# A change to a kernel

A Trainium2 kernel in raw Bass. Each change is traced through the code before it is run; then its result is given, and at the end why.

## The inputs

From the reference program:

~~~python
D_MODEL = 1024
BATCH = 1
SEQ = 256
DEPTH = 2
DEC_BATCH = 8
DEC_SEQ = 8
PAST_LEN = 2048
PAGE_SIZE = 128
D_MIX = D_MODEL
D_ATTN = D_MIX // 2
D_HG = D_MIX // 4
D_CONV = D_MIX - D_ATTN - D_HG
HEAD_DIM = 64
N_HEADS = D_ATTN // HEAD_DIM
N_KV_HEADS = 2
D_KV = N_KV_HEADS * HEAD_DIM
WINDOW = 128
ROPE_THETA = 10000.0
HG_DV = 64
HG_HEADS = D_HG // HG_DV
HG_DK = 64
D_FORGET = HG_HEADS * HG_DK
HG_CHUNK = 64
CONV_WIDTH = 3
D_IN = D_ATTN + 2 * D_KV + 2 * D_FORGET + 2 * D_HG + 3 * D_CONV
D_FF = 2816
FFN_RES_WEIGHT = 0.5
N_SUB = 3
RMS_EPS = 1e-6
NEG_BIG = -1e30
kernel_name = 'hymba_hgrn2_swa_conv_macaron_step'
F32 = jnp.float32
_drawn_inputs = setup_inputs
def setup_inputs(seed: int = 0) -> dict:
    key = jax.random.key(seed)
    ks = jax.random.split(key, 24)
    def nrm(k, shape, s):
        return jax.random.normal(k, shape, F32) * s
    win_buf = min(WINDOW, PAST_LEN)
    return {
        'x_prompt': nrm(ks[0], (BATCH, SEQ, D_MODEL), 1.0),
        'x_sample': nrm(ks[1], (DEC_BATCH, DEC_SEQ, D_MODEL), 1.0),
        'cache_k_win': nrm(ks[2], (DEPTH, DEC_BATCH, win_buf, N_KV_HEADS, HEAD_DIM), 1.0),
        'cache_v_win': nrm(ks[3], (DEPTH, DEC_BATCH, win_buf, N_KV_HEADS, HEAD_DIM), 1.0),
        'state_hgrn': nrm(ks[4], (DEPTH, DEC_BATCH, HG_HEADS, HG_DK, HG_DV), 0.5),
        'state_conv': nrm(ks[5], (DEPTH, DEC_BATCH, CONV_WIDTH - 1, D_CONV), 1.0),
        'c_prompt': nrm(ks[6], (BATCH, D_MODEL), 1.0),
        'c_sample': nrm(ks[7], (DEC_BATCH, D_MODEL), 1.0),
        'ada_w': nrm(ks[8], (DEPTH, D_MODEL, N_SUB * 3 * D_MODEL), 0.5 * D_MODEL ** -0.5),
        'ada_b': nrm(ks[9], (DEPTH, N_SUB * 3 * D_MODEL), 0.01),
        'norm_pre': 1.0 + nrm(ks[10], (DEPTH, N_SUB, D_MODEL), 0.05),
        'norm_post': 1.0 + nrm(ks[11], (DEPTH, N_SUB, D_MODEL), 0.05),
        'ffn_w_in': nrm(ks[12], (DEPTH, 2, D_MODEL, 2 * D_FF), D_MODEL ** -0.5),
        'ffn_w_out': nrm(ks[13], (DEPTH, 2, D_FF, D_MODEL), D_FF ** -0.5),
        'mix_w_in': nrm(ks[14], (DEPTH, D_MODEL, D_IN), D_MODEL ** -0.5),
        'mix_w_out': nrm(ks[15], (DEPTH, D_MIX, D_MODEL), D_MIX ** -0.5),
        'attn_sinks': nrm(ks[16], (DEPTH, N_HEADS), 0.5),
        'hgrn_lower_bounds': nrm(ks[17], (DEPTH, D_FORGET), 0.5),
        'hgrn_gnorm': 1.0 + nrm(ks[18], (DEPTH, HG_DV), 0.05),
        'conv_w': nrm(ks[19], (DEPTH, CONV_WIDTH, D_CONV), CONV_WIDTH ** -0.5),
    }
def setup_inputs(seed=0):
    import zlib
    import numpy as np
    out = dict(_drawn_inputs(seed))
    spreads = {}
    factors = {}
    for name, (base, spread) in spreads.items():
        noise = np.random.default_rng([zlib.crc32(name.encode()), seed]).standard_normal(out[name].shape)
        drawn = base * np.exp(spread * noise) if base else spread * noise
        out[name] = __import__('jax').numpy.asarray(drawn.astype(out[name].dtype))
    for name, factor in factors.items():
        out[name] = (out[name] * factor).astype(out[name].dtype)
    return out
~~~

## The kernel

This version passes the check below. Parts that the changes do not touch are left out, as marked.

~~~python
from contextlib import ExitStack
import numpy as np
import concourse.bass as bass
from concourse import mybir
F32 = mybir.dt.float32
F32R = mybir.dt.float32r
ACT = mybir.ActivationFunctionType
ALU = mybir.AluOpType
AX = mybir.AxisListType
P = 128
D = 1024
KT = D // P
DEPTH = 2
TP, NB, TS = 256, 8, 8
T = TP + NB * TS
NS = 1 + NB
DFF = 2816
FT = DFF // P
# ... lines 19 to 26 left out
IT_IN, IT_OUT, IT_MI, IT_MO = 11, 4, 5, 2
# ... lines 28 to 35 left out
START = 8
UNITS = 36
U_A, U_B, U_C = 0, 12, 24
# ... lines 39 to 45 left out
C_ID, C_ROT, C_ONE, C_BD, C_SEL = 0, 128, 256, 384, 512
# ... lines 47 to 51 left out
C_SQ = C_GR + NL * CH
C_RS = C_SQ + NB
NC_ = C_RS + T
# ... lines 55 to 62 stand in the diff
    i = np.arange(P)
    c[i, C_ID + i] = 1
    lo = i % HD < HD // 2
# ... lines 66 to 99 left out
def trunk(nc, A, O):
    ctx = ExitStack()
    with ctx:
        def sb(name, shape, dt=F32):
            return ctx.enter_context(nc.sbuf_tensor(name, shape, dt))
        def sem(name):
            return ctx.enter_context(nc.semaphore(name))
        x = sb("x", [P, KT, T])
        y = sb("y", [P, KT, T])
        sq = sb("sq", [P, KT, T])
        hmh = sb("hmh", [P, KT, T], F32R)
        hml = sb("hml", [P, KT, T], F32R)
# ... lines 112 to 114 left out
        ada = sb("ada", [P, 2, 1024])
        cst = sb("cst", [P, NC_])
        par2 = sb("par2", [P, DEPTH, NR])
        par = sb("par", [P, NR])
# ... lines 119 to 123 left out
        cT = sb("cT", [P, KT, 32])
        adp = sb("adp", [P, 256])
        mod = [sb(f"mod{g}", [P, 24, NS]) for g in "ABC"]
        rt = sb("rt", [P, T])
        rst = sb("rst", [P, T])
        rst2 = sb("rst2", [P, T])
        acc = sb("acc", [P, T])
        dec = sb("dec", [P, 2, 12])
# ... lines 132 to 140 left out
        big = sb("big", [P, 4920])
        PS = ctx.enter_context(nc.psum_tensor("PS", [P, 8, 512], F32))
        sg = y[:, 0:2, :]
        hf = y[:, 2:4, :]
        yf = y[:, :, :].rearrange("p a b -> p (a b)")
        sf = sq[:, :, :].rearrange("p a b -> p (a b)")
# ... lines 147 to 152 stand in the diff
        LV = big[:, 0:3840].rearrange("p (l a t) -> p l (a t)", l=6, a=2)
        DS = big[:, 0:1024].rearrange("p (c a v) -> p c a v", c=4, a=2)
        vm = big[0:64, 1024:3072].rearrange("p (h b v) -> p h b v", h=4, b=NB)
# ... lines 156 to 166 left out
        ones = cst[:, C_ONE:C_ONE + P]
# ... lines 168 to 171 left out
        mskp = cst[:, C_MP:C_MP + 256]
        msks = cst[:, C_MS:C_MS + 384].rearrange("p (g k) -> p g k", g=2)
        gram = cst[:, C_GR:C_GR + NL * CH]
# ... lines 175 to 180 stand in the diff
        s_used = [sem(f"s_used{i}") for i in (0, 1)]
        s_ada = [sem(f"s_ada{i}") for i in (0, 1)]
        s_part = sem("s_part")
        s_adp = sem("s_adp")
        s_adt = sem("s_adt")
        s_mod = sem("s_mod")
        s_c = sem("s_c")
        s_gread = sem("s_gread")
        s_uread = sem("s_uread")
# ... lines 190 to 195 stand in the diff
        s_pr = sem("s_pr")
        s_x = sem("s_x")
        s_xs = sem("s_xs")
        s_sqx = sem("s_sqx")
        s_xst = sem("s_xst")
        s_r = sem("s_r")
# ... lines 202 to 207 stand in the diff
        s_out = sem("s_out")
        s_st = sem("s_st")
        s_ach = sem("s_ach")
        s_dch = sem("s_dch")
        s_pch = sem("s_pch")
        s_held = sem("s_held")
        s_pch2 = sem("s_pch2")
# ... lines 215 to 221 stand in the diff
        MIN_ = A["m_in"].rearrange("l u p n -> (l u) p n")
        MOUT = A["m_out"].rearrange("l u p n -> (l u) p n")
        ADA = A["ada_w"].rearrange("l u p n -> (l u) p n")
        class Chain:
# ... lines 226 to 229 left out
                ins.then_inc(self.s, 1)
                return self.base + self.n
            def wait(self, value):
# ... lines 233 to 249 stand in the diff
                    sp.dma_start(ada[:, half, :], src[:, 1024 * half:1024 * (half + 1)]).then_inc(s_ada[half], 16)
            def weights(g, slot, src, width):
                sp.wait_ge(s_hi[slot], g + 1)
                sp.wait_ge(s_lo[slot], g + 1)
                sp.dma_start(raw[:, slot, 0:width], src).then_inc(s_raw[slot], 16)
# ... lines 255 to 260 left out
            def ffn_out(l, f, off, uoff):
                with sp.Fori(0, IT_OUT) as it:
                    for slot in (0, 1):
# ... lines 264 to 271 stand in the diff
                for it in range(IT_MI):
                    for slot in (0, 1):
                        weights(l * ITS + OFF_MI + it, slot, MIN_[l * 2 * IT_MI + it * 2 + slot], W_IN)
                    conditioning(START + l * UNITS + U_B + 4 + it, ADA[l * UNITS + U_B + 4 + it])
                    if it == 0:
                        sp.wait_ge(s_used[1], l * ITS + OFF_MI + 1)
                        sp.dma_start(kc[:, :, 0:WIN], A["k"][l]).then_inc(s_cache, 16)
                        sp.dma_start(vc[:], A["v"][l]).then_inc(s_cache, 16)
                        sp.dma_start(s0[:], A["s"][l]).then_inc(s_cache, 16)
                for it in range(IT_MO):
                    for slot in (0, 1):
                        weights(l * ITS + OFF_MO + it, slot, MOUT[l * 2 * IT_MO + it * 2 + slot], W_IN)
                    if it == 0:
                        conditioning(START + l * UNITS + U_B + 9, ADA[l * UNITS + U_B + 9])
# ... lines 286 to 292 stand in the diff
        @block.tensor
        def _(pe):
            mm = nc.tensor.matmul
            def mm3(out, slot, col, rhi, rlo, first, last):
                hi, lo = WHI[:, slot, col:col + P], WLO[:, slot, col:col + P]
# ... lines 298 to 312 stand in the diff
                pe.wait_ge(s_mod, u + 1)
                for i in (0, 1):
                    last = mm(PS[:, 7, 16 * i:16 * i + NS], adp[:, i * P:(i + 1) * P], sel, start=True, stop=True)
                last.then_inc(s_adt, 1)
# ... lines 317 to 327 stand in the diff
                    pe.wait_ge(s_sqx, KT * n + k + 1)
                    last = mm(PS[:, 5, 0:T], ones, sq[:, k, :], start=(k == 0), stop=(k == KT - 1))
                last.then_inc(s_xst, 1)
            def y_stats(n):
                pe.wait_ge(s_acc, 4 * n + 5)
                mm(PS[:, 4, 0:T], ones, acc[:], start=True, stop=True).then_inc(s_pst, 1)
            def ffn_in(l, f, off, uoff):
# ... lines 335 to 354 stand in the diff
                    if uoff is not None:
                        partial(START + l * UNITS + uoff + it)
# ... lines 357 to 362 stand in the diff
                                last = mm3(PS[:, 4 + t, 0:T], slot, i * 256 + t * P, hh[:, k, :], hl[:, k, :],
                                           k == 0, k == FT - 1)
                        last.then_inc(s_used[slot], 1)
# ... lines 366 to 374 left out
            def recurrence(l):
# ... lines 376 to 379 left out
                for h in range(4):
                    a, e = h // 2, h % 2
                    rows = slice(64 * e, 64 * e + 64)
                    for cp in range(3):
                        bank = 2 + n % 4
# ... lines 385 to 410 left out
                last.then_inc(ev["ds"], 1)
                pe.wait_ge(ev["dss"], l + 1)
                pe.wait_ge(ev["at"], 12 * (l + 1))
# ... lines 414 to 447 left out
            def attention(l):
# ... lines 449 to 471 left out
                last.then_inc(ev["sc"], 1)
# ... lines 473 to 517 left out
                for n in (0, 1):
                    rows = slice(64 * n, 64 * n + 64)
                    mm(PS[rows, 2, 0:256], va[0:64, 2, rows], PN[:, 256 * n:256 * (n + 1)], start=True, stop=True)
                    for b in range(NB):
                        c0 = (b // 4) * P + 32 * (b % 4)
                        last = mm(PS[rows, 2, c0:c0 + 32], vc[:, b, rows], PC[:, 256 * n + c0:256 * n + c0 + 32],
# ... lines 524 to 532 stand in the diff
                ffn_in(l, 0, OFF_F0I, U_A)
# ... lines 534 to 545 stand in the diff
                    pair(1, 2)
                    summed(START + l * UNITS + U_B + 4 + it)
                recurrence(l)
                attention(l)
                for it in range(IT_MO):
                    g = l * ITS + OFF_MO + it
                    u = START + l * UNITS + U_B + 10 + it
                    if it == 0:
                        partial(u - 1)
                        summed(u - 1)
                        pe.wait_ge(ev["mixl"], 3 * (l + 1))
                    else:
                        pe.wait_ge(s_sqp, 12 * l + 6)
                    split_ready(0, g)
                    pair(0, 0)
                    partial(u)
                    split_ready(1, g)
                    if it == 1:
                        pe.wait_ge(s_sqp, 12 * l + 7)
                    pair(1, 2)
                    summed(u)
                y_stats(3 * l + 1)
                x_stats(3 * l + 2)
                ffn_in(l, 1, OFF_F1I, U_C)
                ffn_out(l, 1, OFF_F1O, None)
                y_stats(3 * l + 2)
        @block.scalar
        def _(act):
            a_ = nc.scalar.activation
            ch = Chain(act, s_ach, ACT_CHAIN)
            def hi_split(slot, g, width):
                act.wait_ge(s_raw[slot], 16 * (g + 1))
                act.wait_ge(s_used[slot], g + 1)
                a_(WHI[:, slot, 0:width], raw[:, slot, 0:width], ACT.Copy).then_inc(s_hi[slot], 1)
            def ada_copy(u):
                act.wait_ge(s_part, u + 2)
                act.wait_ge(s_adt, u + 1)
                a_(adp[:], PS[:, 6, 0:256], ACT.Copy).then_inc(s_adp, 1)
# ... lines 584 to 589 left out
            def rms(bank, out, done, scale, ready, value):
                act.wait_ge(ready, value)
# ... lines 592 to 612 stand in the diff
                ada_copy(u0)
                def body(it, width):
                    g = l * ITS + off + it
                    i = (2 * l + f) * IT_IN + it
                    act.wait_ge(s_used[0], g + 2)
                    act.wait_ge(s_uread, i + 1)
                    a_(sg, PS[:, 0:2, 0:T], ACT.Silu).then_inc(s_gread, 1)
                    hi_split(0, g + 1, width)
                    ada_copy(u0 + 1 + it)
                    hi_split(1, g + 1, width)
                    act.wait_ge(s_uread, i + 2)
                    a_(hh[:, bass.ds(it * 2, 2), :], hf, ACT.Copy).then_inc(s_hh, 1)
# ... lines 625 to 627 left out
            def ffn_out(l, f, off, uoff, n):
                def body(it, width):
                    g = l * ITS + off + it
                    if width:
                        hi_split(0, g + 1, width)
                    if uoff is not None:
                        ada_copy(START + l * UNITS + uoff + it)
                    act.wait_ge(s_used[1], g + 2)
                    squares(bass.ds(it * 2, 2), 4, 4 * n + it).then_inc(s_sqp, 1)
                    if width:
                        hi_split(1, g + 1, width)
# ... lines 639 to 641 left out
            def recurrence(l):
# ... lines 643 to 648 left out
                a_(vtok[0:64, 2, :], PS[0:64, 1, 0:256], ACT.Copy).then_inc(ev["it"], 1)
# ... lines 650 to 660 left out
                a_(ktok[0:64, 2, :], PS[0:64, 1, 0:256], ACT.Copy).then_inc(ev["kt"], 1)
# ... lines 662 to 664 left out
                a_(o4[:, :, 1:4:2, :], PS[:, 3, 0:4 * CH].rearrange("p (a c t) -> p a c t", a=2, c=2),
                   ACT.Copy).then_inc(ev["oev"], 1)
                act.wait_ge(ev["oev"], 2 * (l + 1))
                a_(z[:, Z_I:Z_I + 2, :], z[:, Z_Q:Z_Q + 2, :], ACT.Square).then_inc(ev["osq"], 1)
# ... lines 669 to 672 left out
                a_(hmh[:, 4:6, :], z[:, Z_Q:Z_Q + 2, :], ACT.Copy).then_inc(ev["oh"], 1)
            def attention(l):
                act.wait_ge(ev["vtp"], l + 1)
                a_(va[:, 0:2, :], PS[:, 5, 0:256], ACT.Copy)
                a_(va[0:64, 2, :], PS[0:64, 5, 256:384], ACT.Copy).then_inc(ev["vt"], 1)
# ... lines 678 to 683 left out
                last.then_inc(ev["exd"], 1)
# ... lines 685 to 690 left out
                last.then_inc(ev["exd"], 1)
                act.wait_ge(ev["pt"], 3 * l + 1)
                a_(PT[:, 0:2, :], PS[:, 2:4, :], ACT.Copy).then_inc(ev["ptd"], 1)
                act.wait_ge(ev["pv"], 3 * l + 1)
                a_(hmh[:, 0:4, 0:P], PS[:, 4, :].rearrange("p (a t) -> p a t", a=4), ACT.Copy).then_inc(ev["pvd"], 1)
                act.wait_ge(ev["pt"], 3 * l + 2)
                a_(PT[:, :, :], PS[:, 0:4, :], ACT.Copy).then_inc(ev["ptd"], 1)
                act.wait_ge(ev["pv"], 3 * l + 2)
                a_(hmh[:, 0:4, P:TP], PS[:, 5, :].rearrange("p (a t) -> p a t", a=4), ACT.Copy).then_inc(ev["pvd"], 1)
                act.wait_ge(ev["pt"], 3 * l + 3)
                a_(PC, PS[:, 0, :], ACT.Copy)
                a_(PN, PS[0:64, 1, :], ACT.Copy).then_inc(ev["ptd"], 1)
                act.wait_ge(ev["pv"], 3 * l + 3)
                for a in range(4):
                    last = a_(hmh[:, a, TP:T].rearrange("p (b t) -> p b t", t=TS),
                              PS[:, 2, 0:256].rearrange("p (b a t) -> p a b t", a=4, t=TS)[:, a], ACT.Copy)
# ... lines 707 to 721 stand in the diff
                    hi_split(slot, l * ITS, W_IN)
                exp_set()
                x_norm(3 * l, 2)
                ffn_in(l, 0, OFF_F0I, U_A)
                ffn_out(l, 0, OFF_F0O, U_B, 3 * l)
                exp_set()
                y_norm(3 * l)
                x_norm(3 * l + 1, 0)
                silu_set()
                for it in range(IT_MI):
                    g = l * ITS + OFF_MI + it
                    act.wait_ge(s_used[0], g + 2)
                    a_(z[:, 4 * it:4 * it + 2, :], PS[:, 0:2, 0:T],
                       ACT.Silu if 4 * it == Z_G else ACT.Copy).then_inc(s_za, 1)
# ... lines 736 to 740 left out
                for e in (0, 1):
                    act.dma_start(O["sp"][l, e], DS[64 * e:64 * e + 64, 3, :, 64 * e:64 * e + 64]).then_inc(s_st, 16)
# ... lines 743 to 746 left out
                act.dma_start(O["kp"][l], z[:, Z_K, P:TP]).then_inc(s_out, 16)
                act.dma_start(O["ks"][l], kc[:, :, TS:WIN + TS]).then_inc(s_out, 16)
                act.dma_start(O["vp"][l], va[:, 1, :]).then_inc(s_out, 16)
                act.dma_start(O["vs"][l, 0:WIN - TS], vc[TS:WIN, :, :]).then_inc(s_out, 16)
# ... lines 751 to 754 left out
                for it in range(IT_MO):
# ... lines 756 to 758 left out
                    squares(slice(4 * it, 4 * it + 2), 0, n).then_inc(s_sqp, 1)
                    hi_split(0, g + 1, W_IN)
                    ada_copy(START + l * UNITS + U_B + 10 + it)
                    act.wait_ge(s_used[1], g + 2)
                    squares(slice(4 * it + 2, 4 * it + 4), 2, n + 1).then_inc(s_sqp, 1)
                    hi_split(1, g + 1, W_IN)
                y_norm(3 * l + 1)
                x_norm(3 * l + 2, 1)
                act.wait_ge(s_out, 16 * 7 * (l + 1))
                ffn_in(l, 1, OFF_F1I, U_C)
                ffn_out(l, 1, OFF_F1O, None, 3 * l + 2)
                exp_set()
                y_norm(3 * l + 2)
                assert ch.n == ACT_CHAIN, ch.n
        @block.vector
        def _(dve):
            v = nc.vector
            tt, ts, stt = v.tensor_tensor, v.tensor_scalar, v.scalar_tensor_tensor
            ch = Chain(dve, s_dch, DVE_CHAIN)
            def lo_split(slot, g, width):
                dve.wait_ge(s_hi[slot], g + 2)
                tt(WLO[:, slot, 0:width], raw[:, slot, 0:width], WHI[:, slot, 0:width].bitcast(F32),
                   ALU.subtract).then_inc(s_lo[slot], 1)
            def mod_out(u, m, j, bias):
                dve.wait_ge(s_adt, u + 2)
                src = PS[:, 7, 0:32].rearrange("p (i s) -> p i s", i=2)[:, :, 0:NS]
                tt(mod[m][:, bass.ds(j, 2), :], src, bias.unsqueeze(2).to_broadcast([P, 2, NS]), ALU.add)\
                    .then_inc(s_mod, 1)
            def ready(u):
                dve.wait_ge(s_mod, u + 2)
            def group_bias(m, j):
                return par[:, bass.ds(R_AB + 24 * m + j, 2)]
            def gate_ready(m, sub, weight):
# ... lines 792 to 833 stand in the diff
                                          ALU.mult, ALU.mult))
                term(0)
                for k in range(KT):
                    if k + 1 < KT:
                        term(k + 1)
# ... lines 839 to 845 stand in the diff
                tt(acc[:], acc[:], sq[:, 1, :], ALU.add).then_inc(s_acc, 1)
            def ffn_in(l, f, off, uoff, m):
                u0 = START + l * UNITS + uoff
                mod_out(u0, m, 0, group_bias(m, 0))
                def body(it, width):
                    g = l * ITS + off + it
                    i = (2 * l + f) * IT_IN + it
                    lo_split(0, g + 1, width)
                    dve.wait_ge(s_used[1], g + 2)
                    dve.wait_ge(s_gread, i + 2)
                    dve.wait_ge(s_hl, i + 1)
                    tt(hf, sg, PS[:, 2:4, 0:T], ALU.mult).then_inc(s_uread, 1)
                    mod_out(u0 + 1 + it, m, 2 * it + 2, group_bias(m, 2 * it + 2))
                    lo_split(1, g + 1, width)
                    dve.wait_ge(s_hh, i + 1)
                    dve.wait_ge(s_uread, i + 2)
                    tt(hl[:, bass.ds(it * 2, 2), :], hf, hh[:, bass.ds(it * 2, 2), :].bitcast(F32),
                       ALU.subtract).then_inc(s_hl, 1)
                with dve.Fori(0, IT_IN - 1) as it:
                    body(it, W_IN)
                body(IT_IN - 1, W_OUT)
# ... lines 867 to 872 stand in the diff
                    g = l * ITS + off + it
                    if width:
                        lo_split(0, g + 1, width)
                    if uoff is not None:
                        mod_out(START + l * UNITS + uoff + it, 1, 2 * it, group_bias(1, 2 * it))
                    if width:
                        lo_split(1, g + 1, width)
                    add_squares(4 * n + it)
# ... lines 881 to 883 left out
            def recurrence(l):
# ... lines 885 to 899 left out
                for s in (0, 1):
# ... lines 901 to 907 left out
                    stt(w, w, -1.0, w, ALU.mult, ALU.min).then_inc(ev["d0"], 1)
# ... lines 909 to 928 left out
                tt(zf1, zf1, kk, ALU.mult).then_inc(ev["kh"], 1)
                n = 0
                for h in range(4):
                    for cp in range(3):
                        rows, w = (slice(0, P), NL) if cp < 2 else (slice(0, 64), NLS)
                        dve.wait_ge(ev["gr"], 12 * l + n + 1)
                        tt(am[rows, 0:w * CH], PS[rows, 2 + n % 4, 0:w * CH], gram[rows, 0:w * CH],
                           ALU.mult).then_inc(ev["am"], 1)
                        dve.wait_ge(ev["am"], 12 * l + n + 1)
                        v.tensor_reduce(AT[rows, h, cp, :], am[rows, 0:w * CH].rearrange("p (i t) -> p t i", t=CH),
                                        AX.X, ALU.add).then_inc(ev["at"], 1)
                        n += 1
                        dve.wait_ge(ev["at"], 12 * l + n)
                dve.wait_ge(ev["ds"], l + 1)
# ... lines 943 to 975 left out
                tt(zo, zo, z[:, Z_G:Z_G + 2, :], ALU.mult).then_inc(ev["og"], 1)
                dve.wait_ge(ev["oh"], l + 1)
                dve.wait_ge(ev["og"], l + 1)
                tt(hml[:, 4:6, :], zo, hmh[:, 4:6, :].bitcast(F32), ALU.subtract).then_inc(ev["mixl"], 1)
            def attention(l):
# ... lines 981 to 983 left out
                dve.wait_ge(ev["pc"], l + 1)
# ... lines 985 to 995 left out
                dve.wait_ge(ev["sc"], l + 1)
# ... lines 997 to 1013 left out
                dve.wait_ge(ev["exd"], 2 * l + 1)
                ch.link(v.reciprocal(den[:, 0:16], den[:, 0:16]))
                tt(SC0[:, :, 0:P], SC0[:, :, 0:P], den[:, 0:8].unsqueeze(2).to_broadcast([P, 8, P]),
                   ALU.mult).then_inc(ev["exn"], 1)
                tt(SC1[:, :, 0:256], SC1[:, :, 0:256], den[:, 8:16].unsqueeze(2).to_broadcast([P, 8, 256]),
                   ALU.mult).then_inc(ev["ssd"], 1)
                dve.wait_ge(ev["exd"], 2 * l + 2)
                ch.link(v.reciprocal(den[:, 16:20], den[:, 16:20]))
                s3 = SS.rearrange("p n g k -> p (n g) k")[:, :, 0:192]
                tt(s3, s3, den[:, 16:20].unsqueeze(2).to_broadcast([P, 4, 192]), ALU.mult).then_inc(ev["sexn"], 1)
# ... lines 1024 to 1027 left out
                dve.wait_ge(ev["pvd"], 3 * l + 3)
                tt(seq(hml[:, 0:4, :]), PS[:, 2, 0:256].rearrange("p (b a t) -> p a b t", a=4, t=TS),
                   seq(hmh[:, 0:4, :].bitcast(F32)), ALU.subtract).then_inc(ev["mixl"], 1)
# ... lines 1031 to 1039 stand in the diff
                ch2.link(tt(lbt[:, 2, :], lbt[:, 2, :], lb2[:, d, :], ALU.max))
            tt(lbt[:, 0:DEPTH, :], lb2[:], lbt[:, 2:3, :].to_broadcast([P, DEPTH, 2]), ALU.subtract)\
                .then_inc(ev["lbd"], 1)
            dve.wait_ge(ev["lbe"], 1)
# ... lines 1044 to 1047 left out
            ch2.link(tt(lbt[:, 0:DEPTH, :], lbt[:, 0:DEPTH, :], lbt[:, 3:4, :].to_broadcast([P, DEPTH, 2]), ALU.mult))
            ch2.link(v.tensor_copy(lbt[:, 2, :], lbt[:, 0, :]))
            for d in range(DEPTH):
# ... lines 1051 to 1058 stand in the diff
                    lo_split(slot, l * ITS, W_IN)
# ... lines 1060 to 1071 stand in the diff
                    dve.wait_ge(s_used[1], g + 2)
                    v.tensor_copy(z[:, 4 * it + 2:4 * it + 4, :], PS[:, 2:4, 0:T]).then_inc(s_zd, 1)
                    mod_out(START + l * UNITS + U_B + 4 + it, 1, 8 + 2 * it, group_bias(1, 8 + 2 * it))
                    lo_split(1, g + 1, W_IN)
                dve.wait_ge(s_zd, 5 * l + 6)
# ... lines 1077 to 1084 stand in the diff
                    n = 12 * l + 4 + 2 * it
                    lo_split(0, g + 1, W_IN)
                    add_squares(n)
# ... lines 1088 to 1096 stand in the diff
                assert ch.n == DVE_CHAIN, ch.n
        @block.gpsimd
        def _(pool):
            g_ = nc.gpsimd
            tt = g_.tensor_tensor
            ch = Chain(pool, s_pch, POOL_CHAIN)
# ... lines 1103 to 1109 stand in the diff
                    return t[:, :, TP + 2:SEG].rearrange("p a (b w) -> p a b w", w=TS + 2)[:, :, :, start:start + width]
                def seqs(t):
                    return t[:, :, TP:T].rearrange("p a (b t) -> p a b t", t=TS)
# ... lines 1113 to 1121 left out
                for j in range(3):
# ... lines 1123 to 1126 left out
                               ALU.mult))
                    if j:
                        ch.link(tt(zc, zc, zh, ALU.add))
# ... lines 1130 to 1140 stand in the diff
    def cols(a):
        a = a.reshape(*a.shape[:-1], a.shape[-1] // P, P)
        return np.moveaxis(a, (-1, -2), (0, 1))
# ... lines 1144 to 1157 left out
    at = 0
# ... lines 1159 to 1167 left out
    m_out = units(i["mix_w_out"][:, rows, :])
    ada = units(i["ada_w"])
    ada = np.concatenate([ada[:, 8:36], np.roll(ada[:, 0:8], -1, axis=0)], axis=1)
# ... lines 1171 to 1177 stand in the diff
    for n in range(NKV):
        par[:, :, R_SINKS + n] = i["attn_sinks"][:, n * NG + t]
    par[:, :, R_GN] = np.tile(i["hgrn_gnorm"], (1, 2))
# ... lines 1181 to 1207 left out
def kernel(**inputs):
# ... lines 1209 to 1212 left out
    A = {k: nc.dram_tensor("in_" + k, a.shape, F32, kind="ExternalInput").ap() for k, a in arrays.items()}
# ... lines 1214 to 1216 left out
    return tuple(np.ascontiguousarray(a) for a in returned({k: r["out_" + k] for k in OUTS}))
~~~

## The check

Each version is built for the chip and then run in the instruction-level simulator with its race detector on. The run must end, and the outputs must be finite and agree with the reference within bounds. A version can fail by a data race, a semaphore race, a deadlock, NaN or inf, wrong values, a read of memory that it has not written, or a refusal by the build. The simulator fills memory that was never written with NaN and refuses most reads of bytes that still belong to an earlier tile.

## Change 1, to the kernel above

~~~diff
--- before.py
+++ after.py
@@ -55,8 +55,9 @@
 R_AB, R_PRE, R_POST, R_SINK, R_SINKS, R_GN, R_CW = 0, 72, 96, 120, 128, 130, 131
 NR = 137
 ACT_CHAIN = 7
-DVE_CHAIN = 64
-POOL_CHAIN = 7
+DVE_CHAIN = 49
+POOL_CHAIN = 19
+SAMPLES_AT = 3
 SEG = TP + 2 + NB * (TS + 2)
 def constants():
     c = np.zeros((P, NC_), np.float32)
@@ -147,6 +148,9 @@
         kk, bb, eb = yf[:, 0:640], yf[:, 640:1280], yf[:, 1280:1920]
         am = yf[:, 1920:1920 + NL * CH]
         it_, kt_, at_ = (sf[:, n * 768:(n + 1) * 768] for n in range(3))
+        zfl = z[:, :, :].rearrange("p a b -> p (a b)")
+        first = [zfl[:, 0:2048], zfl[:, 2048:4096], zfl[:, 4096:6144], big[:, 0:2048], big[:, 2048:4096],
+                 yf[:, 0:2048], ada[:, :, :].rearrange("p a b -> p (a b)"), zfl[:, 0:2048]]
         vtok = it_.rearrange("p (a b) -> p a b", a=3)
         ktok = kt_.rearrange("p (a b) -> p a b", a=3)
         AT = at_.rearrange("p (h c t) -> p h c t", h=4, c=3)
@@ -175,6 +179,8 @@
         seqm = cst[:, C_SQ:C_SQ + NB]
         rset = cst[:, C_RS:C_RS + T]
         s_load = sem("s_load")
+        s_xin = sem("s_xin")
+        s_first = [sem(f"s_first{i}") for i in range(START)]
         s_raw = [sem(f"s_raw{i}") for i in (0, 1)]
         s_hi = [sem(f"s_hi{i}") for i in (0, 1)]
         s_lo = [sem(f"s_lo{i}") for i in (0, 1)]
@@ -190,6 +196,7 @@
         s_hh = sem("s_hh")
         s_hl = sem("s_hl")
         s_sqp = sem("s_sqp")
+        s_sqd = sem("s_sqd")
         s_acc = sem("s_acc")
         s_acc0 = sem("s_acc0")
         s_pst = sem("s_pst")
@@ -202,6 +209,9 @@
         s_mt = sem("s_mt")
         s_hmh = sem("s_hmh")
         s_hml = sem("s_hml")
+        s_ms = sem("s_ms")
+        s_hms = sem("s_hms")
+        s_hls = sem("s_hls")
         s_za = sem("s_za")
         s_zd = sem("s_zd")
         s_cache = sem("s_cache")
@@ -215,7 +225,7 @@
         ev = {}
         for n in ("e f g b d0 e0 z0 ends eb kh0 kh itp it ktp kt gr am ds dss obk oev osq ost orr og oh "
                   "vm dsm s0n rot qk vtp vt sc scd ex exn pt ptd pv pvd ss ssd sex sexn spt sptd spv spvd "
-                  "cv cst mixl kvo exd at lbd lbe pc").split():
+                  "cv cst mixl kvo exd at lbd lbe pc gs d35 zl vtok dec").split():
             ev[n] = sem("e_" + n)
         WIN_ = A["w_in"].rearrange("l f u p n -> (l f u) p n")
         WOUT = A["w_out"].rearrange("l f u p n -> (l f u) p n")
@@ -233,17 +243,25 @@
                 self.eng.wait_ge(self.s, value)
             def link(self, ins):
                 self.wait(self.mark(ins))
+        def by_seq(t, k0):
+            return t[:, k0:k0 + KT, 1:NS].unsqueeze(3).to_broadcast([P, KT, NB, TS])
+        def seq(t):
+            return t[:, :, TP:T].rearrange("p k (b t) -> p k b t", t=TS)
         def hold(eng):
             eng.sem_inc(s_held, 1)
         block = ctx.enter_context(nc.Block())
         @block.sync
         def _(sp):
             sp.dma_start(cT[:, :, 0:NS], A["c"]).then_inc(s_load, 16)
-            sp.dma_start(cst[:], A["cst"]).then_inc(s_load, 16)
             sp.dma_start(par2[:], A["par"].rearrange("l p n -> p l n")).then_inc(s_load, 16)
             sp.dma_start(lb2[:], A["lb"]).then_inc(s_load, 16)
             sp.dma_start(cpv[:], A["cprev"]).then_inc(s_load, 16)
-            sp.dma_start(y[:], A["x"]).then_inc(s_load, 16)
+            sp.dma_start(cst[:], A["cst"]).then_inc(s_load, 16)
+            for u in range(START):
+                if u == START - 1:
+                    sp.dma_start(x[:], A["x"]).then_inc(s_xin, 16)
+                    sp.wait_ge(s_part, 2)
+                sp.dma_start(first[u], ADA[(DEPTH - 1) * UNITS + U_C + 4 + u]).then_inc(s_first[u], 16)
             def conditioning(u, src):
                 sp.wait_ge(s_part, u + 1)
                 for half in (0, 1):
@@ -264,8 +282,6 @@
                         weights(l * ITS + off + it, slot, WOUT[(l * 2 + f) * 2 * IT_OUT + it * 2 + slot], W_OUT)
                     if uoff is not None:
                         conditioning(START + l * UNITS + uoff + it, ADA[l * UNITS + uoff + it])
-            with sp.Fori(0, START) as u:
-                conditioning(u, ADA[(DEPTH - 1) * UNITS + U_C + 4 + u])
             with sp.Fori(0, DEPTH) as l:
                 ffn_in(l, 0, OFF_F0I, U_A)
                 ffn_out(l, 0, OFF_F0O, U_B)
@@ -286,7 +302,8 @@
                     conditioning(START + l * UNITS + U_B + 10 + it, ADA[l * UNITS + U_B + 10 + it])
                 ffn_in(l, 1, OFF_F1I, U_C)
                 ffn_out(l, 1, OFF_F1O, None)
-            sp.wait_ge(s_x, 8 * (3 * DEPTH + 1))
+            sp.wait_ge(s_x, KT * (3 * DEPTH + 1))
+            sp.wait_ge(s_xs, 3 * DEPTH + 1)
             sp.dma_start(O["x"], x[:]).then_inc(s_out, 16)
             sp.wait_ge(s_out, 16 * (1 + 7 * DEPTH))
             sp.wait_ge(s_st, 32 * DEPTH)
@@ -298,15 +315,19 @@
                 mm(out, hi, rhi, start=first, stop=False)
                 mm(out, hi, rlo, start=False, stop=False)
                 return mm(out, lo, rhi, start=False, stop=last)
-            def partial(u):
-                pe.wait_ge(s_ada[0], 16 * (u + 1))
-                pe.wait_ge(s_ada[1], 16 * (u + 1))
+            def partial(u, src=None):
+                if src is None:
+                    pe.wait_ge(s_ada[0], 16 * (u - START + 1))
+                    pe.wait_ge(s_ada[1], 16 * (u - START + 1))
+                    src = first[6]
+                else:
+                    pe.wait_ge(s_first[u], 16)
                 pe.wait_ge(s_adp, u + 1)
                 for i in (0, 1):
                     for j in range(4):
                         k = 2 * j + i
-                        last = mm(PS[32 * j:32 * j + 32, 6, 0:256], cT[:, k, :],
-                                  ada[:, k // 4, (k % 4) * 256:(k % 4 + 1) * 256], start=(i == 0), stop=(i == 1))
+                        last = mm(PS[32 * j:32 * j + 32, 6, 0:256], cT[:, k, :], src[:, k * 256:(k + 1) * 256],
+                                  start=(i == 0), stop=(i == 1))
                 last.then_inc(s_part, 1)
             def summed(u):
                 pe.wait_ge(s_adp, u + 2)
@@ -317,11 +338,17 @@
             def split_ready(slot, g):
                 pe.wait_ge(s_hi[slot], g + 2)
                 pe.wait_ge(s_lo[slot], g + 2)
-            def pair(slot, bank, tiles=KT):
+            def pair(slot, bank, norm=None, hook=None):
+                if norm is not None:
+                    pe.wait_ge(s_hls, norm + 1)
                 for t in (0, 1):
-                    for k in range(tiles):
+                    for k in range(KT):
+                        if norm is not None and t == 0:
+                            pe.wait_ge(s_hml, KT * norm + k + 1)
                         last = mm3(PS[:, bank + t, 0:T], slot, k * 256 + t * P, hmh[:, k, :], hml[:, k, :],
-                                   k == 0, k == tiles - 1)
+                                   k == 0, k == KT - 1)
+                        if hook:
+                            hook(t * KT + k)
                 last.then_inc(s_used[slot], 1)
             def x_stats(n):
                 for k in range(KT):
@@ -335,20 +362,22 @@
                 u0 = START + l * UNITS + uoff
                 partial(u0)
                 summed(u0)
-                pe.wait_ge(s_hml, (KT + 1) * (3 * l + 2 * f + 1))
-                hold(pe)
-                with pe.Fori(0, IT_IN) as it:
+                def body(it, n=None):
                     g = l * ITS + off + it
                     split_ready(0, g)
                     pe.wait_ge(s_gread, (2 * l + f) * IT_IN + it + 1)
-                    pair(0, 0)
+                    pair(0, 0, n)
                     partial(u0 + 1 + it)
                     split_ready(1, g)
                     pe.wait_ge(s_uread, (2 * l + f) * IT_IN + it + 1)
                     pair(1, 2)
                     summed(u0 + 1 + it)
+                body(0, 3 * l + 2 * f)
+                hold(pe)
+                with pe.Fori(1, IT_IN) as it:
+                    body(it)
             def ffn_out(l, f, off, uoff):
-                pe.wait_ge(s_hl, (2 * l + f + 1) * IT_IN + 1)
+                pe.wait_ge(s_hl, (2 * l + f) * IT_IN + (FT // 2 + 1) // 2 + 1)
                 hold(pe)
                 with pe.Fori(0, IT_OUT) as it:
                     g = l * ITS + off + it
@@ -357,6 +386,8 @@
                     pe.wait_ge(s_sqp, 4 * (3 * l + 2 * f) + it + 1)
                     for slot in (0, 1):
                         split_ready(slot, g)
+                        if slot:
+                            pe.wait_ge(s_hl, (2 * l + f + 1) * IT_IN + 1)
                         for t in (0, 1):
                             for i in range(FT // 2):
                                 k = slot * (FT // 2) + i
@@ -524,9 +555,9 @@
                                   start=False, stop=True, skip_group_check=True)
                 last.then_inc(ev["pv"], 1)
             pe.wait_ge(s_c, 1)
-            pe.wait_ge(s_load, 16 * 6)
-            with pe.Fori(0, START) as u:
-                partial(u)
+            pe.wait_ge(s_load, 16 * 5)
+            for u in range(START):
+                partial(u, first[u])
                 summed(u)
             with pe.Fori(0, DEPTH) as l:
                 x_stats(3 * l)
@@ -534,12 +565,11 @@
                 ffn_out(l, 0, OFF_F0O, U_B)
                 y_stats(3 * l)
                 x_stats(3 * l + 1)
-                pe.wait_ge(s_hml, (KT + 1) * (3 * l + 2))
                 for it in range(IT_MI):
                     g = l * ITS + OFF_MI + it
                     split_ready(0, g)
                     pe.wait_ge(s_za, 5 * l + it + 1)
-                    pair(0, 0)
+                    pair(0, 0, 3 * l + 1 if it == 0 else None)
                     partial(START + l * UNITS + U_B + 4 + it)
                     split_ready(1, g)
                     pe.wait_ge(s_zd, 5 * l + it + 1)
@@ -592,21 +622,23 @@
                 ch.link(a_(rt[:], PS[:, bank, 0:T], ACT.Ln, bias=EPS, scale=scale))
                 a_(out, rt[:], ACT.Exp, scale=-0.5).then_inc(done, 1)
             def x_norm(n, m):
+                act.wait_ge(s_xs, n + 1)
                 for k in range(KT):
                     act.wait_ge(s_x, KT * n + k + 1)
                     a_(sq[:, k, :], x[:, k, :], ACT.Square).then_inc(s_sqx, 1)
                 rms(5, rst[:], s_r, 1.0 / D, s_xst, n + 1)
-                act.wait_ge(s_mt, (KT + 1) * n + 1)
-                a_(hmh[:, :, TP:T], sq[:, :, TP:T], ACT.Copy).then_inc(s_hmh, 1)
                 for k in range(KT):
-                    act.wait_ge(s_mt, (KT + 1) * n + k + 2)
+                    act.wait_ge(s_mt, KT * n + k + 1)
                     a_(hmh[:, k, 0:TP], sq[:, k, 0:TP], ACT.Identity, bias=mod[m][:, 8 + k, 0:1]).then_inc(s_hmh, 1)
+                    if k == SAMPLES_AT:
+                        act.wait_ge(s_ms, n + 1)
+                        a_(hmh[:, :, TP:T], sq[:, :, TP:T], ACT.Copy).then_inc(s_hms, 1)
             def y_norm(n):
                 rms(4, rst2[:], s_pr, 1.0 / D, s_pst, n + 1)
             def squares(out_tiles, bank, pair_):
-                a_(y[:, out_tiles, :], PS[:, bank:bank + 2, 0:T], ACT.Copy)
                 act.wait_ge(s_acc, pair_ + 1)
-                return a_(sq[:, 0:2, :], PS[:, bank:bank + 2, 0:T], ACT.Square)
+                a_(sq[:, 0:2, :], PS[:, bank:bank + 2, 0:T], ACT.Square).then_inc(s_sqd, 1)
+                return a_(y[:, out_tiles, :], PS[:, bank:bank + 2, 0:T], ACT.Copy)
             def ffn_in(l, f, off, uoff):
                 silu_set()
                 u0 = START + l * UNITS + uoff
@@ -707,15 +739,16 @@
                 last.then_inc(ev["pvd"], 1)
                 act.wait_ge(ev["cv"], l + 1)
                 a_(hmh[:, 6:8, :], z[:, Z_CC:Z_CC + 2, :], ACT.Copy).then_inc(ev["cst"], 1)
-            act.wait_ge(s_load, 16 * 6)
+            act.wait_ge(s_load, 16 * 5)
             act.wait_ge(ev["kvo"], 1)
             silu_set()
             a_(cT[:, :, 0:NS], cT[:, :, 0:NS], ACT.Silu).then_inc(s_c, 1)
             act.wait_ge(ev["lbd"], 1)
             exp_set()
             a_(lbt[:, 0:DEPTH, :], lbt[:, 0:DEPTH, :], ACT.Exp).then_inc(ev["lbe"], 1)
-            with act.Fori(0, START) as u:
+            for u in range(START):
                 ada_copy(u)
+            act.wait_ge(s_xin, 16)
             with act.Fori(0, DEPTH) as l:
                 ch.base, ch.n = l * ACT_CHAIN, 0
                 for slot in (0, 1):
@@ -792,42 +825,33 @@
                 g = mod[m][:, 0:KT, :]
                 post = par[:, R_POST + KT * sub:R_POST + KT * (sub + 1)]
                 ch.link(stt(g, g, weight, post.unsqueeze(2).to_broadcast([P, KT, NS]), ALU.mult, ALU.mult))
-            def by_seq(t, k0):
-                return t[:, k0:k0 + KT, 1:NS].unsqueeze(3).to_broadcast([P, KT, NB, TS])
-            def seq(t):
-                return t[:, :, TP:T].rearrange("p k (b t) -> p k b t", t=TS)
-            def x_norm(n, m, sub):
+            def scale_ready(m, params):
                 sc = mod[m][:, 16:24, :]
-                pre = par[:, R_PRE + KT * sub:R_PRE + KT * (sub + 1)]
-                ch.link(stt(sc, sc, 1.0, pre.unsqueeze(2).to_broadcast([P, KT, NS]), ALU.add, ALU.mult))
+                pre = params[:, R_PRE + KT * m:R_PRE + KT * (m + 1)]
+                return stt(sc, sc, 1.0, pre.unsqueeze(2).to_broadcast([P, KT, NS]), ALU.add, ALU.mult)
+            def x_norm(n, m):
                 dve.wait_ge(s_r, n + 1)
-                xs, rs = x[:, :, TP:T], rst[:, TP:T].unsqueeze(1).to_broadcast([P, KT, NB * TS])
-                ch.link(tt(sq[:, :, TP:T], xs, rs, ALU.mult))
-                ch.link(tt(seq(sq), seq(sq), by_seq(mod[m], 16), ALU.mult))
-                tt(seq(sq), seq(sq), by_seq(mod[m], 8), ALU.add).then_inc(s_mt, 1)
                 def scaled(k):
                     stt(sq[:, k, 0:TP], x[:, k, 0:TP], mod[m][:, 16 + k, 0:1], rst[:, 0:TP],
                         ALU.mult, ALU.mult).then_inc(s_mt, 1)
                 def low(k):
-                    dve.wait_ge(s_hmh, (KT + 1) * n + k + 2)
-                    dve.wait_ge(s_mt, (KT + 1) * n + k + 2)
+                    dve.wait_ge(s_hmh, KT * n + k + 1)
+                    dve.wait_ge(s_mt, KT * n + k + 1)
                     stt(hml[:, k, 0:TP], sq[:, k, 0:TP], mod[m][:, 8 + k, 0:1], hmh[:, k, 0:TP].bitcast(F32),
                         ALU.add, ALU.subtract).then_inc(s_hml, 1)
                 scaled(0)
                 scaled(1)
-                dve.wait_ge(s_hmh, (KT + 1) * n + 1)
-                dve.wait_ge(s_mt, (KT + 1) * n + 1)
-                tt(hml[:, :, TP:T], sq[:, :, TP:T], hmh[:, :, TP:T].bitcast(F32), ALU.subtract).then_inc(s_hml, 1)
                 for k in range(KT):
                     if k + 2 < KT:
                         scaled(k + 2)
                     low(k)
+                    if k == SAMPLES_AT:
+                        dve.wait_ge(s_hms, n + 1)
+                        tt(hml[:, :, TP:T], sq[:, :, TP:T], hmh[:, :, TP:T].bitcast(F32),
+                           ALU.subtract).then_inc(s_hls, 1)
             def y_norm(n, m):
                 dve.wait_ge(s_pr, n + 1)
-                rs = rst2[:, TP:T].unsqueeze(1).to_broadcast([P, KT, NB * TS])
-                ch.link(tt(sq[:, :, TP:T], y[:, :, TP:T], rs, ALU.mult))
-                ch.link(tt(seq(sq), seq(sq), by_seq(mod[m], 0), ALU.mult))
-                tt(x[:, :, TP:T], x[:, :, TP:T], sq[:, :, TP:T], ALU.add)
+                dve.wait_ge(s_sqp, 4 * n + 5)
                 done = {}
                 def term(k):
                     done[k] = ch.mark(stt(sq[:, k, 0:TP], y[:, k, 0:TP], mod[m][:, k, 0:1], rst2[:, 0:TP],
@@ -839,7 +863,7 @@
                     ch.wait(done[k])
                     tt(x[:, k, 0:TP], x[:, k, 0:TP], sq[:, k, 0:TP], ALU.add).then_inc(s_x, 1)
             def add_squares(pair_):
-                dve.wait_ge(s_sqp, pair_ + 2)
+                dve.wait_ge(s_sqd, pair_ + 1)
                 dve.wait_ge(s_acc, pair_ + 1)
                 tt(acc[:], acc[:], sq[:, 0, :], ALU.add).then_inc(s_acc0, 1)
                 dve.wait_ge(s_acc0, pair_ + 1)
@@ -867,6 +891,8 @@
             def ffn_out(l, f, off, uoff, m, sub, n):
                 ready(START + l * UNITS + (U_A if f == 0 else U_C) + 11)
                 gate_ready(m, sub, 0.5)
+                scale_ready(m, par).then_inc(ev["gs"], 1)
+                dve.wait_ge(ev["gs"], n + 2)
                 ch.link(v.memset(acc[:], 0.0))
                 hold(dve)
                 def body(it, width):
@@ -1031,9 +1057,7 @@
                 dve.wait_ge(ev["cst"], l + 1)
                 tt(hml[:, 6:8, :], z[:, Z_CC:Z_CC + 2, :], hmh[:, 6:8, :].bitcast(F32),
                    ALU.subtract).then_inc(ev["mixl"], 1)
-            dve.wait_ge(s_load, 16 * 6)
-            for k in range(KT):
-                v.tensor_copy(x[:, k, :], y[:, k, :]).then_inc(s_x, 1)
+            dve.wait_ge(s_load, 16 * 5)
             ch2 = Chain(dve, s_pch2, 0)
             ch2.link(v.tensor_copy(lbt[:, 2, :], lb2[:, 0, :]))
             for d in range(1, DEPTH):
@@ -1051,8 +1075,11 @@
                 if d:
                     ch2.link(tt(lbt[:, 2, :], lbt[:, 2, :], lbt[:, d, :], ALU.add))
                 ch2.link(tt(lb2[:, d, :], lbt[:, 2, :], lbt[:, 0, :], ALU.subtract))
-            with dve.Fori(0, START) as u:
-                mod_out(u, 2, 8 + 2 * u, par2[:, DEPTH - 1, bass.ds(R_AB + 56 + 2 * u, 2)])
+            for u in range(START):
+                mod_out(u, 2, 8 + 2 * u, par2[:, DEPTH - 1, R_AB + 56 + 2 * u:R_AB + 58 + 2 * u])
+            ready(START - 1)
+            scale_ready(2, par2[:, DEPTH - 1, :]).then_inc(ev["gs"], 1)
+            dve.wait_ge(ev["gs"], 1)
             with dve.Fori(0, DEPTH) as l:
                 ch.base, ch.n = l * DVE_CHAIN, 0
                 for slot in (0, 1):
@@ -1060,12 +1087,11 @@
                 v.tensor_copy(lbc[:, 0, :], lb2[:, l, :])
                 ts(lbc[:, 1, :], lb2[:, l, :], -1.0, 1.0, ALU.mult, ALU.add)
                 ch.link(v.tensor_copy(par[:], par2[:, l, :]))
-                ready(START + l * UNITS - 1)
-                x_norm(3 * l, 2, 0)
+                x_norm(3 * l, 2)
                 ffn_in(l, 0, OFF_F0I, U_A, 0)
                 ffn_out(l, 0, OFF_F0O, U_B, 0, 0, 3 * l)
                 y_norm(3 * l, 0)
-                x_norm(3 * l + 1, 0, 1)
+                x_norm(3 * l + 1, 0)
                 for it in range(IT_MI):
                     g = l * ITS + OFF_MI + it
                     lo_split(0, g + 1, W_IN)
@@ -1077,8 +1103,6 @@
                 recurrence(l)
                 attention(l)
                 mod_out(START + l * UNITS + U_B + 9, 1, 18, group_bias(1, 18))
-                ready(START + l * UNITS + U_B + 3)
-                gate_ready(1, 1, 1.0)
                 ch.link(v.memset(acc[:], 0.0))
                 for it in range(IT_MO):
                     g = l * ITS + OFF_MO + it
@@ -1088,9 +1112,12 @@
                     mod_out(START + l * UNITS + U_B + 10 + it, 1, 20 + 2 * it, group_bias(1, 20 + 2 * it))
                     lo_split(1, g + 1, W_IN)
                     add_squares(n + 1)
+                ready(START + l * UNITS + U_B + 11)
+                gate_ready(1, 1, 1.0)
+                scale_ready(1, par).then_inc(ev["gs"], 1)
+                dve.wait_ge(ev["gs"], 3 * l + 3)
                 y_norm(3 * l + 1, 1)
-                ready(START + l * UNITS + U_B + 11)
-                x_norm(3 * l + 2, 1, 2)
+                x_norm(3 * l + 2, 1)
                 ffn_in(l, 1, OFF_F1I, U_C, 2)
                 ffn_out(l, 1, OFF_F1O, None, 2, 2, 3 * l + 2)
                 y_norm(3 * l + 2, 2)
@@ -1103,7 +1130,25 @@
             for s in (*s_hi, *s_lo, *s_used, s_part, s_adp, s_adt, s_mod, s_gread, s_uread, s_hl,
                       s_sqp, s_acc, s_za, s_zd):
                 pool.sem_inc(s, 1)
+            pool.sem_inc(s_xs, 1)
+            pool.sem_inc(s_x, KT)
             g_.memset(cT[:, :, NS:32], 0.0).then_inc(ev["kvo"], 1)
+            xs, ys, qs_, rs, rs2 = seq(x[:]), seq(y[:]), seq(sq[:]), *(
+                t[:, TP:T].rearrange("p (b t) -> p b t", t=TS).unsqueeze(1).to_broadcast([P, KT, NB, TS])
+                for t in (rst, rst2))
+            def x_norm(n, m):
+                pool.wait_ge(ev["gs"], n + 1)
+                pool.wait_ge(s_r, n + 1)
+                ch.link(tt(qs_, xs, rs, ALU.mult))
+                ch.link(tt(qs_, qs_, by_seq(mod[m], 16), ALU.mult))
+                tt(qs_, qs_, by_seq(mod[m], 8), ALU.add).then_inc(s_ms, 1)
+            def y_norm(n, m):
+                pool.wait_ge(ev["gs"], n + 2)
+                pool.wait_ge(s_sqp, 4 * n + 5)
+                pool.wait_ge(s_pr, n + 1)
+                ch.link(tt(qs_, ys, rs2, ALU.mult))
+                ch.link(tt(qs_, qs_, by_seq(mod[m], 0), ALU.mult))
+                tt(xs, xs, qs_, ALU.add).then_inc(s_xs, 1)
             def conv(l):
                 zc, zh, zb = (z[:, a:a + 2, :] for a in (Z_CC, Z_CH, Z_B))
                 def rows(t, start, width):
@@ -1130,11 +1175,17 @@
                 tt(zc, zc, zb, ALU.mult).then_inc(ev["cv"], 1)
             with pool.Fori(0, DEPTH) as l:
                 ch.base, ch.n = l * POOL_CHAIN, 0
+                x_norm(3 * l, 2)
+                y_norm(3 * l, 0)
+                x_norm(3 * l + 1, 0)
                 conv(l)
                 pool.wait_ge(ev["rot"], l + 1)
                 tt(z[:, Z_K, :], z[:, Z_K, :], cosT, ALU.mult)
                 tt(z[:, Z_A:Z_A + 4, :], z[:, Z_A:Z_A + 4, :], cosT.unsqueeze(1).to_broadcast([P, 4, T]),
                    ALU.mult).then_inc(ev["pc"], 1)
+                y_norm(3 * l + 1, 1)
+                x_norm(3 * l + 2, 1)
+                y_norm(3 * l + 2, 2)
                 assert ch.n == POOL_CHAIN, ch.n
 def laid_out(i):
     c = np.ascontiguousarray
@@ -1171,7 +1222,8 @@
     ab = np.concatenate([i["ada_b"][:, 2048:], np.roll(i["ada_b"][:, :2048], -1, axis=0)], axis=1)
     par = np.empty((DEPTH, P, NR), np.float32)
     par[:, :, R_AB:R_AB + 72] = ab.reshape(DEPTH, 72, P).transpose(0, 2, 1)
-    par[:, :, R_PRE:R_PRE + 24] = i["norm_pre"].reshape(DEPTH, 24, P).transpose(0, 2, 1)
+    pre = np.roll(i["norm_pre"].reshape(3 * DEPTH, KT, P), -1, axis=0)
+    par[:, :, R_PRE:R_PRE + 24] = pre.reshape(DEPTH, 24, P).transpose(0, 2, 1)
     par[:, :, R_POST:R_POST + 24] = i["norm_post"].reshape(DEPTH, 24, P).transpose(0, 2, 1)
     par[:, :, R_SINK:R_SINK + NH] = i["attn_sinks"][:, None, :]
     t = np.arange(P) % 32 // TS
~~~

### Trace

1. Hunks in order.
- `DVE_CHAIN` 64→49, `POOL_CHAIN` 7→19, `SAMPLES_AT = 3`.
- `first[0..7]`: views of `z`, `big`, `yf`, `ada`; `first[7]` aliases `first[0]`.
- New semaphores `s_xin`, `s_first`, `s_sqd`, `s_ms`, `s_hms`, `s_hls`, `ev` names.
- SP: five loads on `s_load`, eight on `s_first[u]`, `x` on `s_xin`; last waits on `s_x`, `s_xs`.
- PE: `partial` with `src`; `pair` waits per k; first `ffn_in` trip peeled; `ffn_out` waits on `s_hl` in two stages.
- ACT: `x_norm` recounted; `squares` reordered; `s_xin` wait.
- DVE: sample columns removed; `scale_ready` moved early on `ev["gs"]`.
- POOL: sample columns of `x_norm`, `y_norm`; presets `s_xs` 1, `s_x` 8.
- Host: `norm_pre` rolled by one sublayer.

2. Chain counts. DVE loses three links per `x_norm` (9) and two per `y_norm` (6): 64−15 = 49. `scale_ready` uses `ev["gs"]`, not the chain. POOL gains two links in each of six calls: 7+12 = 19. Both asserts hold.

3. Startup loads. `s_load` has five DMAs and every waiter asks for 80, the full count. Can `first[7]` overwrite `first[0]` early? `s_part` is preset to 1, `partial(0)` raises it to 2, and `sp.wait_ge(s_part, 2)` stands before that DMA. The increment is on the last matmul; the Trainium skill, "TensorE: Matmul & The Clock Gate", says matmuls finish in program order. The size of `z` is left out; at least five trips of 4 tiles of 320 give 6400 ≥ 6144.

4. `ada` reuse. `conditioning(8)` waits `s_part >= 9`, which follows `partial(7)` and so the read of `first[6]`. It is the first `s_ada` increment, and `16 * (u - START + 1)` gives 16 at u = 8, 32 at u = 9. `src[:, k*256:(k+1)*256]` of the flat view equals the old `ada[:, k // 4, ...]` slice. `first[5]` (`yf`) is next written by `sg`, behind `s_used[0] >= g + 2`, raised by a later matmul. The definitions of `hh`, `hl`, `raw`, `WHI` are left out; whether they alias `z` or `big` cannot be read.

5. First read of `x`. ACT waits `s_xin >= 16` before its loop. DVE `scaled` and POOL `x_norm` read `x` after `s_r >= n + 1`, raised by ACT later in its stream. The DMA is ordered before all three readers.

6. `s_x`, `s_xs`. Preset 8, plus 8 per DVE `y_norm`: `x_norm(1)` k = 0 waits 9, the first update. The end is 8+48 = 56 = 8·7. `s_xs`: preset 1, `x_norm(1)` waits 2, end 7. The store waits on both. DVE increments of `s_x` begin long after the preset, since PE's startup already needs POOL's presets and `kvo`, issued after them.

7. `ev["gs"]`. Startup gives 1. Layer 0: `ffn_out` n = 0 gives 2 and waits 2; the mixer gives 3 and waits 3; `ffn_out` n = 2 gives 4. Layer 1 ends at 7. POOL `x_norm(n)` needs n+1, `y_norm(n)` n+2: `y_norm(5)` needs 7. Inside the layers `gate_ready` is linked before each `scale_ready`, so the gate is covered by the same count.

8. Roll. Flat entry j now holds old j+1. m = 0 gives sublayer 1, m = 1 sublayer 2, m = 2 the next layer's sublayer 0; `par2[:, 1]` with m = 2 is entry 5, old entry 0, for `x_norm(0)`. `ready(U_A + 11)` covers j = 22 (`2 * 10 + 2`), so `mod[m][16:24]` is complete before scaling. In the mixer `ready(U_B + 11)` covers j = 22 of `mod[1]`.

9. Overwrites of `mod` against POOL reads. `mod_out(u0, 2, 0)` in the second `ffn_in` writes `mod[2][0:2]`; POOL's reads of `mod[2]` lie sublayers earlier, behind `s_xs` and `s_hls`. `mod[0]` in layer 1: POOL read it in `y_norm(0)` and `x_norm(1)`. `mod[1][0:8]` is rewritten in the next layer's first `ffn_out`, after `y_norm(1)`. `mod[2][8:24]` is read by POOL `x_norm(3)`, ending in `s_ms`, which DVE sees through `s_hms`. No overlap remains.

10. Norm counts. `s_mt`, `s_hmh`, `s_hml` are 8 per norm; waits `KT * n + k + 1` match. Is there a cycle at k = 3? ACT waits `s_ms`, POOL needs only `s_r` and `gs`; DVE waits `s_hms` after `low(3)`, ACT has issued it after k = 3, needing `s_mt` 4, given by `scaled(3)`. PE waits `s_hls` then `s_hml`. It runs through. The hml sample write reads `sq` samples, ordered POOL → `s_ms` → ACT → `s_hms`.

11. `sq` sample columns. POOL `x_norm` overwrites ACT's squares after `s_r`, which follows `x_stats`. POOL `y_norm` writes after `s_pr`, which follows `y_stats`, `s_acc >= 4n+5` and so the last `add_squares` read. ACT's next squares wait `s_xs` first. `squares` writes `sq[:, 0:2]` after PE work that followed `s_hls` and `s_hml`. POOL's last instruction of `y_norm` and the first of `x_norm` are separated by `s_xs` → ACT → `s_r`; a GpSimd page hazard between cores does not arise, as each link waits for completion.

12. `squares` order. Square raises `s_sqd` (no preset): pair p gives p+1, as `add_squares` waits. `s_sqp` now rides on the copy to `y`; `4n+5` is preset plus four copies, waited on by both `y_norm`s. PE's `s_sqp` wait frees banks 4–5 after both ACT reads, the copy being later in ACT's FIFO queue. The next Square waits `s_acc >= pair_ + 1`, after both DVE reads. The copy overwrites `y[:, 0:2]` (`sg`) and `y[:, 2:4]` (`hf`) after `s_used[1]`, and slot 1 waited the full `s_hl`.

13. Early `ffn_out`. (11+1)//2+1 = 7: six trips done, tiles 0..11; slot 0 reads k = 0..10. `hh` is covered, since each `hl` waits `s_hh`. Slot 1 waits 12 for f = 0, all tiles. Slot 0 writes banks 4–5, `ffn_in` uses 0–3, 6, 7. PE gets here only after its own trip 10, and `split_ready(0, g)` needs DVE's `lo_split(0)` in trip 10, so the overlap is with `hh[20:22]`, `hl[20:22]` only, which slot 0 does not read. The writes of the `Fori` trips use `bass.ds` offsets, resolved at run time.

14. Peeled `ffn_in`. `partial(u0)`, `summed(u0)` precede the norm waits; DVE's `mod_out(u0)` follows its `x_norm`, which needs nothing further from PE. The mixer-out `pair(0, 0)` passes `norm=None`. The purpose of `hold` and any wait on `s_held` are left out; the count of holds is unchanged.

15. Legality. POOL operands are SBUF, four dims, fp32; `by_seq` broadcasts with step 0, and `conv` also broadcasts on POOL. `hmh` is written by ACT and `hml` by DVE as F32R. About 18 new semaphores stay below the 256 on the core, of which some are reserved (the Trainium skill, "Trainium Kernel Development and Optimization"). The matmul sources of `partial` are fp32 SBUF views starting at partition 0.

16. Weighing. No printed line gives a certain fault. The riskiest new access is the DMA into `first[7]` over `first[0]`, closed by `sp.wait_ge(s_part, 2)`; next are the early slot-0 reads closed by the `s_hl >= 7` wait. Residual risk lies in unseen aliases of `z` and `big` racing the startup loads. The version is expected to pass.

Verdict before the run: it passes the check (chance of passing: 70 in 100).

### Result

The version failed with a data race.

~~~text
PsumBankConflict: PSUM bank conflict (core 0): PE WRITE(PS) and the earlier Activation READ(PS) both use PSUM bank 4, partitions 0-31, and nothing orders them: the earlier instruction is Activation instruction #312 and engine PE is only synchronized with Activation instructions through #311.
Prior Instruction I-3964 : ACT Activation out=[dt.float32@y_set+1920:[[2560, 128], [1, 640]]] in=[dt.float32@PS_set+2048:[[4096, 128], [512, 2], [1, 320]], 0, 1, 0] func=ActivationFunctionType.Copy  update:S[s_sqp]++1
Current Instruction I-3136 :  PE Matmult wait:S[s_acc]>=R[PE_tmp_3133] out=[dt.float32@PS_set+2048:[[4096, 128], [1, 320]]] in=[dt.float32@acc_set:[[320, 128], [1, 320]], dt.float32@cst_set+256:[[2584, 128], [1, 128]]] start_tensor_calc=True stop_tensor_calc=True tile_size=(128, 128) tile_position=(0, 0)  update:S[s_pst]++1
~~~

## Trying a fix

The message sets PE's matmul of `y_stats` into bank 4 (wait on `s_acc`, update of `s_pst`) against ACT's Copy from bank 4, which updates `s_sqp`. Instruction #312 is ACT's; PE is ordered only through #311, the Square. The change reversed `squares` and let `add_squares` wait on `s_sqd`, raised by the Square. For this pair `s_acc >= 4n+5` therefore no longer proves that the Copy behind it has finished. Step 12 covered only the next `ffn_out` trip. PE must also see the last Copy: preset 1 and four copies per sublayer make `s_sqp` `4n+5`. The `s_acc` wait stays, for `acc`. A wait in `y_stats` serves all three calls and keeps the early Square. Later writes to banks 0 to 3 and 5 follow this wait in PE's stream.

~~~diff
--- before.py
+++ after.py
@@ -358,4 +358,5 @@
             def y_stats(n):
                 pe.wait_ge(s_acc, 4 * n + 5)
+                pe.wait_ge(s_sqp, 4 * n + 5)
                 mm(PS[:, 4, 0:T], ones, acc[:], start=True, stop=True).then_inc(s_pst, 1)
             def ffn_in(l, f, off, uoff):
~~~

The added wait puts the bank 4 matmul after the Copy that raises `s_sqp` to `4n+5`, the value that the `y_norm` functions of DVE and POOL already ask for. ACT issues that Copy after the Square without needing `s_pst`, so no cycle arises, and later increments follow the counted ones. The added wait changes no count and no space. The remaining risk is a second fault hidden behind this one, in the POOL sample columns, the early slot 0 reads or left-out lines. Chance of passing: 80 in 100.

The patched version passed the check.

The run confirms that the wait on `s_sqp` closes the reported conflict and that no second fault stops the check; the patched version was not run on a chip. The patch cures the fault and gives up the overlap of the `y_stats` matmul with the last Copy. The mixer's call gets more order than bank 4 needs, since its `squares` read banks 0 to 3. No other place needs mending.

## Why change 1 failed

The rule comes from the Trainium skill, "PSUM — Partial Sum Buffer": two engines on one bank and quadrant at once raise `PSUM_COLLISION`, and the reader mostly gets wrong data. So a later access by another engine to the same bank and quadrant, here PE's write, needs a wait that reaches the last read.

Before the change the Copy came first and `add_squares` waited on the `s_sqp` that the Square raised, so `s_acc` covered both reads. A chip is exposed too; whether the two overlap in time there is not run.

The trace in hindsight. Step 12 went wrong: "PE's `s_sqp` wait frees banks 4–5 after both ACT reads". That holds between trips of `ffn_out`, but the step never followed the last trip. The wait `4 * (3 * l + 2 * f) + it + 1` tops out at 12 for layer 0's second `ffn_out`, while its fourth Copy makes `s_sqp` 13. The step saw that `4n+5` is "waited on by both `y_norm`s" and did not ask whether PE waits for it. Step 11 named `y_stats` only as a link that protects `sq` and never looked at what it writes. The printed `mm(PS[:, 4, 0:T], ones, acc[:], ...)` behind `s_acc` alone, set beside `dve.wait_ge(s_sqd, pair_ + 1)`, shows the gap where `width` is 0 and `lo_split` is skipped, which the patched version closes. Step 16, "No printed line gives a certain fault", is therefore false. The counts in steps 2, 6, 7 and 13 recount correctly.

To carry over. When two reads of a PSUM bank on one engine are swapped and a consumer's wait moves to the earlier one, list every later access to that bank and quadrant by another engine, the first one after the loop's last trip included. Check that its chain of waits reaches the last read.
